# A change to a kernel

A Trainium2 kernel in Tile. Each change is traced through the code before it is run; then its result is given, and at the end why.

## The inputs

From the reference program:

~~~python
D_MODEL = 1024
BATCH = 1
SEQ = 1024
DEPTH = 2
N_EVEN = (DEPTH + 1) // 2
N_ODD = DEPTH // 2
LRU_WIDTH = D_MODEL // 2
LRU_HEADS = 8
LRU_HEAD_DIM = LRU_WIDTH // LRU_HEADS
LRU_CONV = 4
LRU_C = 8.0
LRU_MIN_RAD = 0.9
LRU_MAX_RAD = 0.999
SC_WIDTH = D_MODEL // 2
SC_CONV = 3
EVEN_IN = 2 * LRU_WIDTH + 3 * SC_WIDTH
SGU_WIDTH = D_MODEL // 2
SGU_HEADS = 8
SGU_HEAD_DIM = SGU_WIDTH // SGU_HEADS
CHUNK = 128
FOX_HEADS = 8
FOX_HEAD_DIM = 64
FOX_WIDTH = FOX_HEADS * FOX_HEAD_DIM
Q_BLOCK = 128
ODD_IN = 2 * SGU_WIDTH + 3 * FOX_WIDTH + FOX_HEADS
D_FF = 2816
FFN_CONV = 3
EPS = 1e-6
kernel_name = "hybrid_rglru_shortconv_sgu_fox_block"
_drawn_inputs = setup_inputs
def setup_inputs(seed: int = 0) -> dict:
    key = jax.random.key(seed)
    ks = jax.random.split(key, 32)
    f32 = jnp.float32
    def dense(k, shape, fan_in):
        return jax.random.normal(k, shape, f32) * fan_in ** -0.5
    def gain(k, shape):
        return 1.0 + 0.05 * jax.random.normal(k, shape, f32)
    def bias(k, shape):
        return 0.1 * jax.random.normal(k, shape, f32)
    a_c = jax.random.uniform(ks[9], (N_EVEN, LRU_WIDTH), f32, LRU_MIN_RAD, LRU_MAX_RAD)
    s_base = a_c ** (1.0 / LRU_C)
    lru_lambda = jnp.log(s_base) - jnp.log1p(-s_base)
    return {
        "x": jax.random.normal(ks[0], (BATCH, SEQ, D_MODEL), f32),
        "mix0_norm": gain(ks[1], (N_EVEN, D_MODEL)),
        "mix0_w_in": dense(ks[2], (N_EVEN, D_MODEL, EVEN_IN), D_MODEL),
        "lru_conv_w": dense(ks[3], (N_EVEN, LRU_CONV, LRU_WIDTH), LRU_CONV),
        "lru_conv_b": bias(ks[4], (N_EVEN, LRU_WIDTH)),
        "lru_wa": dense(ks[5], (N_EVEN, LRU_HEADS, LRU_HEAD_DIM, LRU_HEAD_DIM), LRU_HEAD_DIM),
        "lru_ba": bias(ks[6], (N_EVEN, LRU_WIDTH)),
        "lru_wx": dense(ks[7], (N_EVEN, LRU_HEADS, LRU_HEAD_DIM, LRU_HEAD_DIM), LRU_HEAD_DIM),
        "lru_bx": bias(ks[8], (N_EVEN, LRU_WIDTH)),
        "lru_lambda": lru_lambda,
        "sconv_w": dense(ks[10], (N_EVEN, SC_CONV, SC_WIDTH), SC_CONV),
        "sconv_b": bias(ks[11], (N_EVEN, SC_WIDTH)),
        "mix0_w_out": dense(ks[12], (N_EVEN, LRU_WIDTH + SC_WIDTH, D_MODEL), LRU_WIDTH + SC_WIDTH),
        "mix1_norm": gain(ks[13], (N_ODD, D_MODEL)),
        "mix1_w_in": dense(ks[14], (N_ODD, D_MODEL, ODD_IN), D_MODEL),
        "sgu_norm": gain(ks[15], (N_ODD, SGU_WIDTH)),
        "sgu_w": dense(ks[16], (N_ODD, SGU_HEADS, CHUNK, CHUNK), CHUNK),
        "sgu_b": 1.0 + bias(ks[17], (N_ODD, SGU_HEADS, CHUNK)),
        "fox_bf": bias(ks[18], (N_ODD, FOX_HEADS)),
        "mix1_w_out": dense(ks[19], (N_ODD, SGU_WIDTH + FOX_WIDTH, D_MODEL), SGU_WIDTH + FOX_WIDTH),
        "ffn_norm": gain(ks[20], (DEPTH, D_MODEL)),
        "ffn_up": dense(ks[21], (DEPTH, D_MODEL, 2 * D_FF), D_MODEL),
        "ffn_conv_w": dense(ks[22], (DEPTH, FFN_CONV, 2 * D_FF), FFN_CONV),
        "ffn_conv_b": bias(ks[23], (DEPTH, 2 * D_FF)),
        "ffn_down": dense(ks[24], (DEPTH, D_FF, D_MODEL), D_FF),
        "final_norm": gain(ks[25], (D_MODEL,)),
    }
def setup_inputs(seed=0):
    import zlib
    import numpy as np
    out = dict(_drawn_inputs(seed))
    spreads = {}
    factors = {'lru_ba': 6.802, 'lru_bx': 4.326, 'sgu_norm': 5.299, 'fox_bf': 4.769}
    for name, (base, spread) in spreads.items():
        noise = np.random.default_rng([zlib.crc32(name.encode()), seed]).standard_normal(out[name].shape)
        drawn = base * np.exp(spread * noise) if base else spread * noise
        out[name] = __import__('jax').numpy.asarray(drawn.astype(out[name].dtype))
    for name, factor in factors.items():
        out[name] = (out[name] * factor).astype(out[name].dtype)
    return out
~~~

## The kernel

This version passes the check below. Parts that the changes do not touch are left out, as marked.

~~~python
from contextlib import ExitStack
import concourse.bass as bass
import concourse.tile as tile
from concourse import mybir
from concourse.masks import make_identity
from concourse._compat import with_exitstack
F32 = mybir.dt.float32
F32R = mybir.dt.float32r
AF = mybir.ActivationFunctionType
ALU = mybir.AluOpType
AX = mybir.AxisListType
PSUM = bass.MemoryType.PSUM
DRAM = bass.MemoryType.DRAM
P = 128
T = 1024
H = 512
D = 1024
DC = 8
NH = 8
HD = 64
DFF = 2816
NF = DFF // P
EPS = 1e-6
LRU_C = 8.0
GROUPS = [3] * 6 + [4]
HALF = (slice(0, H), slice(H, T))
START = [(a[0], int(a[1])) for a in "r0 r1 s0 r2 s1 p0 r3 s2 p1 s3 p2 w0 p3".split()]
A_STEPS = ((), (0,), (1,), (2,), (3,), (4,), (5,), (6, 7))
def run(*gens):
    for g in gens:
        for _ in g:
            pass
def weave(main, n_main, fill, n_fill):
    done = 0
    for i, _ in enumerate(main):
        while done * n_main < (i + 1) * n_fill:
            if next(fill, 0) is None:
                done += 1
            else:
                done = n_fill
    run(fill)
class Weights:
    def __init__(self, nc, pool, plan):
        self.nc, self.pool, self.plan = nc, pool, plan
        self.raw, self.ready = [], []
        self.n_dma = self.n_conv = self.n_get = 0
    def _dma(self):
        while self.n_dma < min(self.n_conv + 3, len(self.plan)):
            key, ap = self.plan[self.n_dma]
            k, m = ap.shape[1], ap.shape[2]
            w = self.pool.tile([P, DC, P], F32, tag="wst", bufs=3, name=f"wst{self.n_dma}")
            self.nc.sync.dma_start(w[:, :k, :m], ap)
            self.raw.append((w, k, m))
            self.n_dma += 1
    def ahead(self, depth=3, eng=None):
        self._dma()
        while self.n_conv < min(self.n_get + depth, len(self.plan)):
            w, k, m = self.raw[self.n_conv]
            wh = self.pool.tile([P, DC, P], F32R, tag="wh", bufs=3, name=f"wh{self.n_conv}")
            wl = self.pool.tile([P, DC, P], F32R, tag="wl", bufs=3, name=f"wl{self.n_conv}")
            self.nc.scalar.copy(wh[:, :k, :m], w[:, :k, :m])
            (eng or self.nc.vector).tensor_tensor(
                wl[:, :k, :m], w[:, :k, :m], wh[:, :k, :m].bitcast(F32), op=ALU.subtract)
            self.ready.append((wh, wl))
            self.n_conv += 1
            self._dma()
    def get(self, key):
        assert self.plan[self.n_get][0] == key, (self.plan[self.n_get][0], key)
        self.ahead()
        r = self.ready[self.n_get]
        self.n_get += 1
        return r
@with_exitstack
def trunk(ctx: ExitStack, tc: tile.TileContext, x, mix0_norm, mix0_w_in, lru_conv_w, lru_conv_b,
# ... lines 75 to 81 left out
    def win(w, c0):
        return w[0, :, c0:c0 + P].rearrange("(k p) m -> p k m", p=P)
# ... lines 84 to 92 left out
        def up(f):
            for nm, off in (("g", 0), ("v", DFF)):
                c0 = off + f * P
                plan.append((f"{ly}{nm}{f}",
                             ffn_up[ly, :, c0:c0 + P].rearrange("(k p) m -> p k m", p=P)))
        def dn(h, f0, n):
            for oc in range(DC):
                plan.append((f"{ly}d{h}{f0}{oc}",
                             ffn_down[ly, f0 * P:(f0 + n) * P, oc * P:(oc + 1) * P]
                             .rearrange("(k p) m -> p k m", p=P)))
# ... lines 103 to 121 left out
        def p_sgu(c):
            plan.append((f"1g{c}", win(mix1_w_in, 512 + c * P)))
            plan.append((f"1u{c}", win(mix1_w_in, c * P)))
        def p_qkv(c):
            for i, nm in enumerate("qkv"):
                plan.append((f"1{nm}{c}", win(mix1_w_in, 1024 + 512 * i + c * P)))
# ... lines 128 to 137 left out
    cp = ctx.enter_context(tc.tile_pool(name="const", bufs=1))
    wpool = ctx.enter_context(tc.tile_pool(name="wp", bufs=1))
    tmp = ctx.enter_context(tc.tile_pool(name="tmp", bufs=1))
    big = ctx.enter_context(tc.tile_pool(name="big", bufs=2, space=PSUM))
    dram = ctx.enter_context(tc.tile_pool(name="dr", bufs=1, space=DRAM))
    W = Weights(nc, wpool, plan)
    def t4(name):
        return tmp.tile([P, T], F32, tag="t4", bufs=4, name=name)
    def t2(name):
        return tmp.tile([P, H], F32, tag="t2", bufs=4, name=name)
    def pbig(name):
        return big.tile([P, T], F32, tag="big", name=name)
    sml = {}
    def open_sml(name):
        sml["cm"] = tc.tile_pool(name=f"sml{name}", bufs=4, space=PSUM)
        sml["p"] = sml["cm"].__enter__()
    def close_sml():
        sml["cm"].__exit__(None, None, None)
    open_sml("a")
    def psml(name):
        return sml["p"].tile([P, H], F32, tag="sml", name=name)
    eps = cp.tile([P, 1], F32, name="eps")
    dve.memset(eps, EPS)
    junk = cp.tile([P, 1], F32, name="junk")
    act.activation(junk, eps, AF.Abs_reciprocal_sqrt)
    ident = cp.tile([P, P], F32, name="ident")
    make_identity(nc, ident)
    ones = cp.tile([P, P], F32, name="ones")
    pool.memset(ones, 1.0 / D)
    def load_rows(name, groups):
        n = sum(r for _, r in groups)
        raw = tmp.tile([P, P], F32, tag="praw", bufs=2, name=f"raw_{name}")
        at, offs = 0, []
        for ap, r in groups:
            nc.sync.dma_start(raw[at:at + r, :], ap)
            offs.append(at)
            at += r
        t = cp.tile([P, n], F32, name=f"par_{name}")
        return t, offs, raw, n
    def turn_rows(t, offs, raw, n):
        ps = psml("pt")
        pe.transpose(ps[:, :n], raw[:n, :], ident[:n, :n])
        dve.tensor_copy(t, ps[:, :n])
        return t
    def r1(ap):
        return ap.rearrange("a (c p) -> (a c) p", p=P)
    AH = cp.tile([P, DC, T], F32R, name="AH")
    AL = cp.tile([P, DC, T], F32R, name="AL")
    st = {"hT": None, "pool": None}
    def open_h(name):
        st["pool"] = tc.tile_pool(name=f"h_{name}", bufs=1, side="right")
        p = st["pool"].__enter__()
        st["hT"] = p.tile([P, DC, T], F32, name=f"hT_{name}")
    def close_h():
        st["pool"].__exit__(None, None, None)
        st["hT"] = None
    hdr = dram.tile([P, DC, T], F32, name="hdr")
    class Norm:
        def __init__(self, half, gcol, name):
            self.h, self.gcol, self.name = half, gcol, f"{name}{half}"
            self.hT = st["hT"]
            self.ss = None
        def sq(self, c):
            s = HALF[self.h]
            t = self.ss = (t2(f"ss_{self.name}") if c == 0 else self.ss)
            if c == 0:
                act.activation(t, self.hT[:, c, s], AF.Square)
            else:
                q = t2(f"sq_{self.name}{c}")
                act.activation(q, self.hT[:, c, s], AF.Square)
                dve.tensor_tensor(t, t, q, op=ALU.add)
        def rstd(self):
            ps = psml(f"ms_{self.name}")
            pe.matmul(ps, ones, self.ss, start=True, stop=True)
            r0, q = t2(f"r0_{self.name}"), t2(f"q_{self.name}")
            act.activation(r0, ps, AF.Abs_reciprocal_sqrt, bias=eps)
            dve.scalar_tensor_tensor(q, ps, EPS, r0, op0=ALU.add, op1=ALU.mult)
            dve.scalar_tensor_tensor(q, q, -0.5, r0, op0=ALU.mult, op1=ALU.mult)
            dve.scalar_tensor_tensor(r0, q, 1.5, r0, op0=ALU.add, op1=ALU.mult)
            self.r = r0
        def chunk(self, c):
            s = HALF[self.h]
            y = t2(f"y_{self.name}{c}")
            dve.scalar_tensor_tensor(y, self.hT[:, c, s], self.gcol(c), self.r,
                                     op0=ALU.mult, op1=ALU.mult)
            split(AH[:, c, s], AL[:, c, s], y, pool if c % 2 else dve)
        def rest(self):
            self.rstd()
            for c in range(DC):
                self.chunk(c)
    def rsqrt_set():
        act.activation(junk, eps, AF.Abs_reciprocal_sqrt)
    def split(h, l, src, eng=None):
        act.copy(h, src)
        (eng or dve).tensor_tensor(l, src, h.bitcast(F32), op=ALU.subtract)
    def proj_half(ps, w, s, hook=None):
        wh, wl = w
        for k in range(DC):
            for i, (a, b) in enumerate(((wh, AH), (wh, AL), (wl, AH))):
                pe.matmul(ps, a[:, k], b[:, k, s], start=(k == 0 and i == 0),
                          stop=(k == DC - 1 and i == 2))
            if k == 3 and hook is not None:
                hook()
    def proj(key):
        w = W.get(key)
        ps = pbig(key)
        for s in HALF:
            proj_half(ps[:, s], w, s)
        return ps
    def proj_two(k1, k2, hook=None, between=None):
        w1, w2 = W.get(k1), W.get(k2)
        p1, p2 = pbig(k1), pbig(k2)
        for h, s in enumerate(HALF):
            for p_, w in ((p1, w1), (p2, w2)):
                proj_half(p_[:, s], w, s, hook)
                hook = None
            if h == 0 and between is not None:
                between()
        return p1, p2
    def conv(dst, src, taps, bias):
        n = len(taps)
        act.activation(dst, src, AF.Identity, scale=taps[n - 1], bias=bias)
        for j in range(n - 2, -1, -1):
            dl = n - 1 - j
            dve.scalar_tensor_tensor(dst[:, dl:], src[:, :T - dl], taps[j], dst[:, dl:],
                                     op0=ALU.mult, op1=ALU.add)
    def cols(t, off, n=1):
        return lambda c: t[:, off + c:off + c + 1]
    order = [s for s in ("mix0", "ffn0", "mix1", "ffn1") if s in stages] + ["fin"]
    sp_cm = tc.tile_pool(name="start", bufs=1)
    spl = sp_cm.__enter__()
    g0 = spl.tile([P, D], F32, name="g0")
    xs_, last = [], {}
    class Start:
        def __init__(self, half):
            self.h = half
            self.ss = spl.tile([P, 4, 4], F32, name=f"sss{half}")
        def load(self, tt):
            xt = spl.tile([P, D], F32, tag="x", bufs=5, name=f"x{tt}")
            nc.sync.dma_start(xt, x[tt * P:(tt + 1) * P, :])
            xs_.append(xt)
        def root(self, tt):
            y = t4(f"xn{tt}")
            sm = self.ss[:, tt % 4]
            v, r, q = sm[:, 1:2], sm[:, 2:3], sm[:, 3:4]
            act.activation(y, xs_[tt], AF.Square, accum_out=sm[:, 0:1])
            dve.tensor_scalar(v, sm[:, 0:1], 1.0 / D, EPS, op0=ALU.mult, op1=ALU.add)
            act.activation(r, v, AF.Abs_reciprocal_sqrt)
            dve.tensor_tensor(q, v, r, op=ALU.mult)
            dve.scalar_tensor_tensor(q, q, -0.5, r, op0=ALU.mult, op1=ALU.mult)
            dve.scalar_tensor_tensor(r, q, 1.5, r, op0=ALU.add, op1=ALU.mult)
            return y, r
        def scale(self, tt, y, r):
            dve.scalar_tensor_tensor(y, xs_[tt], r, g0, op0=ALU.mult, op1=ALU.mult)
        def put(self, tt, y):
            for q_ in range(2):
                ps = psml(f"xp{tt}{q_}")
                for i in range(4):
                    c = 4 * q_ + i
                    pe.transpose(ps[:, i * P:(i + 1) * P], y[:, c * P:(c + 1) * P], ident)
                src = ps.rearrange("p (i t) -> p i t", i=4)
                dst = slice(4 * q_, 4 * q_ + 4), slice(tt * P, (tt + 1) * P)
                last["act"] = act.copy(AH[:, dst[0], dst[1]], src)
                last["dve"] = dve.tensor_tensor(
                    AL[:, dst[0], dst[1]], src, AH[:, dst[0], dst[1]].bitcast(F32),
                    op=ALU.subtract)
        def rest(self):
            t0 = 4 * self.h
            if self.h == 0:
                warm = psml("warm")
                for _ in range(12):
                    pe.matmul(warm[:, :P], ident, ident, start=True, stop=True)
            ys = {}
            for op, i in START:
                if op == "r":
                    ys[i] = self.root(t0 + i)
                elif op == "s":
                    self.scale(t0 + i, *ys[i])
                elif op == "p":
                    self.put(t0 + i, ys[i][0])
                elif self.h == 0:
                    W.ahead(1, pool)
            if self.h == 1:
                turn_rows(*par_rows)
                sp_cm.__exit__(None, None, None)
# ... lines 323 to 342 left out
        after = order[order.index(f"mix{ly}") + 1]
        open_h(f"o{ly}")
        hT = st["hT"]
        def residual(oc):
            if ly:
                return
            xc = t4(f"xc{oc}").rearrange("p (n c) -> p n c", n=DC)
            nc.sync.dma_start(xc, x[:, oc * P:(oc + 1) * P].rearrange("(n p) c -> p n c", p=P))
            for h in range(2):
                ps = psml(f"xr{oc}{h}")
                for i in range(4):
                    pe.transpose(ps[:, i * P:(i + 1) * P], xc[:, 4 * h + i], ident)
                act.copy(hT[:, oc, HALF[h]], ps)
# ... lines 356 to 385 left out
    def load_cw(ly):
        w = [ffn_conv_w[ly, k].rearrange("(c p) -> c p", p=P) for k in range(3)]
        b = ffn_conv_b[ly].rearrange("(c p) -> c p", p=P)
        rows = (load_rows(f"c{ly}0", [(w[0], 44), (w[1], 44)]),
                load_rows(f"c{ly}1", [(w[2], 44), (b, 44)]))
        def turn():
            cw[ly] = [turn_rows(*r) for r in rows]
        return turn
    def ffn(ly, norms):
        hT = st["hT"]
        after = order[order.index(f"ffn{ly}") + 1]
# ... lines 397 to 399 left out
        fp = tc.tile_pool(name=f"ffn{ly}", bufs=1)
        pl = fp.__enter__()
        def up_tail(f, pg, pv):
            g = t4(f"cg{ly}{f}")
            conv(g, pg, [t(f) for t in taps], bias(f))
            act.activation(g, g, AF.Silu)
            v = t4(f"cv{ly}{f}")
            conv(v, pv, [t(NF + f) for t in taps], bias(NF + f))
            dve.tensor_tensor(v, v, g, op=ALU.mult)
            ah = pl.tile([P, T], F32R, tag="ah", bufs=nbuf, name=f"ah{ly}{f}")
            al = pl.tile([P, T], F32R, tag="al", bufs=nbuf, name=f"al{ly}{f}")
            split(ah, al, v)
            return ah, al
        def up(f):
            if f == 0:
                pg, pv = proj_two(f"{ly}g{f}", f"{ly}v{f}", norms[1].rest)
            else:
                pg = proj(f"{ly}g{f}")
                pv = proj(f"{ly}v{f}")
            return up_tail(f, pg, pv)
        def down(h, tag, f0, a, oc):
            wh, wl = W.get(f"{ly}d{tag}{f0}{oc}")
            s = HALF[h]
            ps = psml(f"dp{ly}{f0}{h}{oc}")
            n = len(a)
            for k in range(n):
                ah, al = a[k]
                for i, (p_, q_) in enumerate(((wh, ah), (wh, al), (wl, ah))):
                    pe.matmul(ps, p_[:, k], q_[:, s], start=(k == 0 and i == 0),
                              stop=(k == n - 1 and i == 2))
            dve.tensor_tensor(hT[:, oc, s], ps, hT[:, oc, s], op=ALU.add)
        def down_both(f0, a, oc):
            wh, wl = W.get(f"{ly}dx{f0}{oc}")
            n = len(a)
            for h in range(2):
                s = HALF[h]
                ps = psml(f"dp{ly}{f0}{h}{oc}")
                for k in range(n):
                    ah, al = a[k]
                    for i, (p_, q_) in enumerate(((wh, ah), (wh, al), (wl, ah))):
                        pe.matmul(ps, p_[:, k], q_[:, s], start=(k == 0 and i == 0),
                                  stop=(k == n - 1 and i == 2))
                dve.tensor_tensor(hT[:, oc, s], ps, hT[:, oc, s], op=ALU.add)
        def finish(f0, a):
# ... lines 444 to 450 left out
            gf = pl.tile([P, D], F32, name="gf")
            nc.sync.dma_start(gf, final_norm.rearrange("(a d) -> a d", a=1).partition_broadcast(P))
            rsqrt_set()
            def residual(tt):
                r = t4(f"res{tt}")
                for q in range(2):
                    ps = psml(f"rt{tt}{q}")
                    for i in range(4):
                        pe.transpose(ps[:, i * P:(i + 1) * P],
                                     hT[:, 4 * q + i, tt * P:(tt + 1) * P], ident)
                    act.copy(r[:, HALF[q]], ps)
                return r
            def part(ps, tt, k0, k1):
                ts_ = slice(tt * P, (tt + 1) * P)
                for s in HALF:
                    for k in range(k0, k1):
                        (ah, al), (wh, wl) = a[k], ws[k]
                        for i, (p_, q_) in enumerate(((ah, wh), (al, wh), (ah, wl))):
                            pe.matmul(ps[:, s], p_[:, ts_], q_[:, s], start=(k == 0 and i == 0),
                                      stop=(k == n - 1 and i == 2), skip_group_check=True)
            def out_tile(tt, ps, r):
                o_ = t4(f"o{tt}")
                sm = pl.tile([P, 4], F32, tag="fsm", bufs=3, name=f"fsm{tt}")
# ... lines 474 to 526 left out
    def mix0(norms):
        pxa, pga = proj_two("0xa0", "0ga0", between=norms[1].rest)
        yp = tc.tile_pool(name="y0", bufs=1)
        ypl = yp.__enter__()
        Y = ypl.tile([P, DC, T], F32, name="Y0")
        lp = tc.tile_pool(name="l0", bufs=1)
        pl = lp.__enter__()
        small = pl.tile([P, 40], F32, name="lsm")
        lam = par[:, o_lam:o_lam + 4]
        al_, th, e, s_, s2, acc, sp4 = (small[:, 4 * i:4 * i + 4] for i in range(7))
# ... lines 537 to 542 left out
        for _ in range(4):
# ... lines 544 to 552 left out
        dve.tensor_tensor(acc, acc, s_, op=ALU.mult)
        dve.tensor_scalar(sp4, lam, -1.0, 0.0, op0=ALU.mult, op1=ALU.max)
        dve.scalar_tensor_tensor(sp4, acc, 2.0, sp4, op0=ALU.mult, op1=ALU.add)
        dve.tensor_scalar(sp4, sp4, LRU_C / 2, None, op0=ALU.mult)
        gw = []
        for nm, wsrc in (("a", lru_wa), ("x", lru_wx)):
# ... lines 559 to 564 left out
            h_ = pl.tile([P, 4, P], F32R, name=f"gwh{nm}")
            l_ = pl.tile([P, 4, P], F32R, name=f"gwl{nm}")
# ... lines 567 to 569 left out
        def lt(name, bufs=1, dt=F32):
            return pl.tile([P, T], dt, tag=name[:-1], bufs=bufs, name=name)
        def gate(name, w, c, xh, xl):
            out_ = []
            for hh, s in enumerate(HALF):
                ps = psml(f"{name}{hh}")
                for i, (a, b) in enumerate(((w[0], xh), (w[0], xl), (w[1], xh))):
                    pe.matmul(ps, a[:, c], b[:, s], start=i == 0, stop=i == 2)
                out_.append((ps, s))
            return out_
# ... lines 580 to 583 left out
        def y_put(c, h):
            split(AH[:, c, HALF[h]], AL[:, c, HALF[h]], Y[:, c, HALF[h]])
        for c in range(4):
# ... lines 587 to 622 left out
            if c == 3:
                for c_ in range(DC - 1):
                    y_put(c_, 0)
                for s in HALF:
                    dve.tensor_tensor(Y[:, 7, s], pbp[:, s], sc[:, s], op=ALU.mult)
                    if s is HALF[0]:
                        y_put(7, 0)
            else:
                dve.tensor_tensor(Y[:, 4 + c, :], pbp, sc, op=ALU.mult)
        lp.__exit__(None, None, None)
        r = out_proj(0, lambda: [y_put(c, 1) for c in range(DC)])
        yp.__exit__(None, None, None)
        return r
    def mix1(norms):
        norms[1].rest()
        close_h()
        close_sml()
        psf_pool = tc.tile_pool(name="psf", bufs=2, space=PSUM)
        ppt_pool = tc.tile_pool(name="ppt", bufs=1, space=PSUM)
        psf, ppt = psf_pool.__enter__(), ppt_pool.__enter__()
        lp = tc.tile_pool(name="l1", bufs=1)
        pl = lp.__enter__()
        def pfill(name):
            return psf.tile([P, H], F32, tag="pf", name=name)
        def half(key, w, s):
            ps = pfill(key)
            wh, wl = w
            for k in range(DC):
                for i, (a, b) in enumerate(((wh, AH), (wh, AL), (wl, AH))):
                    pe.matmul(ps, a[:, k], b[:, k, s], start=(k == 0 and i == 0),
                              stop=(k == DC - 1 and i == 2))
                if k in (3, 7):
                    yield ps
        fraw = pl.tile([P, DC, NH], F32, name="fraw")
        pool.dma_start(fraw, mix1_w_in[0, :, 2560:2568].rearrange("(k p) m -> p k m", p=P))
        fst = pl.tile([P, DC, 16], F32R, name="fst")
        split(fst[:, :, 0:8], fst[:, :, 8:16], fraw)
        bf = pl.tile([8, 1], F32, name="bf")
        pool.dma_start(bf, fox_bf.rearrange("a h -> h a"))
        sel = pl.tile([16, 8], F32, name="sel")
        dve.tensor_tensor(sel, ident[0:16, 0:8], ident[0:16, 8:16], op=ALU.add)
        cdr = dram.tile([NH, T], F32, name="cdr")
        ydr = dram.tile([P, DC, T], F32, name="ydr")
        lx, on8, cr = t4("lx"), t4("on8"), t4("cr")
        pool.memset(on8[:8], 1.0)
        for hh, s in enumerate(HALF):
            pf = pfill(f"f{hh}")
            for k in range(DC):
                for i, b in enumerate((AH, AL)):
                    pe.matmul(pf[0:16], fst[:, k], b[:, k, s], start=(k == 0 and i == 0),
                              stop=(k == DC - 1 and i == 1))
            rows = t2(f"frow{hh}")
            act.copy(rows[0:16], pf[0:16])
            pg = ppt.tile([P, H], F32, tag="acc", name=f"fl{hh}")
            pe.matmul(pg[0:8], sel, rows[0:16], start=True, stop=True)
            dve.tensor_scalar(lx[0:8, s], pg[0:8], bf, None, op0=ALU.add)
        act.activation(cr[0:8], lx[0:8], AF.Abs)
        act.activation(cr[0:8], cr[0:8], AF.Sigmoid)
        act.activation(cr[0:8], cr[0:8], AF.Ln)
        dve.scalar_tensor_tensor(lx[0:8], lx[0:8], 0.0, cr[0:8], op0=ALU.min, op1=ALU.add)
        dve.tensor_tensor_scan(cr[0:8], on8[0:8], lx[0:8], 0.0, op0=ALU.mult, op1=ALU.add)
        nc.sync.dma_start(cdr, cr[0:8])
        stk = {}
        def qkv(pr, first=False):
            e, o_ = 2 * pr, 2 * pr + 1
            for h_ in (e, o_):
                stk[h_] = [pl.tile([P, T], F32R, tag=t, bufs=3, name=f"{t}{h_}")
                           for t in ("qs", "kh")]
                stk[h_].append(pl.tile([P, DC, P], F32R, tag="vv", bufs=3, name=f"vv{h_}"))
                stk[h_].append(pl.tile([P, T], F32, tag="cb", bufs=2, name=f"cb{h_}"))
                nc.sync.dma_start(stk[h_][3], cdr[h_:h_ + 1, :].partition_broadcast(P))
            kl = pl.tile([P, T], F32R, tag="kl", bufs=2, name=f"kl{pr}")
            stk[e].append(kl[0:64])
            stk[o_].append(kl[64:128])
            lo, hi = slice(0, 64), slice(64, 128)
            def tail_q(ps, s):
                for h_, r, nr in ((e, lo, hi), (o_, hi, lo)):
                    q = stk[h_][0]
                    act.activation(q[r, s], ps[r], AF.Copy, scale=-(HD ** -0.5))
                    dve.scalar_tensor_tensor(q[nr, s], ps[r], -(HD ** -0.5), q[r, s].bitcast(F32),
                                             op0=ALU.mult, op1=ALU.subtract)
            def tail_k(ps, s):
                for h_, r, nr in ((e, lo, hi), (o_, hi, lo)):
                    k_ = stk[h_][1]
                    act.copy(k_[r, s], ps[r])
                    dve.tensor_tensor(kl[r, s], ps[r], k_[r, s].bitcast(F32), op=ALU.subtract)
                    pool.tensor_copy(k_[nr, s], k_[r, s].bitcast(F32))
            def tail_v(ps, s, hh):
                v = t2(f"v{pr}{hh}")
                act.copy(v, ps)
                pt = pfill(f"vt{pr}{hh}")
                for i in range(4):
                    pe.transpose(pt[:, i * P:(i + 1) * P], v[:, i * P:(i + 1) * P], ident)
                pv = pt.rearrange("p (n c) -> p n c", n=4)
                for h_, r in ((e, lo), (o_, hi)):
                    vv = stk[h_][2][:, 4 * hh:4 * hh + 4]
                    act.copy(vv[:, :, lo], pv[:, :, r])
                    dve.tensor_tensor(vv[:, :, hi], pv[:, :, r], vv[:, :, lo].bitcast(F32),
                                      op=ALU.subtract)
            def one(nm, w, hh):
                s = HALF[hh]
                for ps in half(f"1{nm}{pr}{hh}", w, s):
                    yield
                {"q": tail_q, "k": tail_k}[nm](ps, s) if nm != "v" else tail_v(ps, s, hh)
                yield
            if first:
                ws = [W.get(f"1{nm}{pr}") for nm in "qkv"]
                for hh in range(2):
                    for nm, w in zip("qkv", ws):
                        yield from one(nm, w, hh)
            else:
                for nm in "qkv":
                    w = W.get(f"1{nm}{pr}")
                    for hh in range(2):
                        yield from one(nm, w, hh)
        def attn(h_):
            qs, kh, vv, cb, kl = stk[h_]
            r0 = 64 * (h_ % 2)
            qr = qs[r0:r0 + 64]
            pts = {}
            def soft(j):
                n = (j + 1) * P
                q_ = slice(j * P, n)
                S = pbig(f"S{h_}{j}")
                for a in range(0, n, H):
                    b = min(a + H, n)
                    pe.matmul(S[:, a:b], qs[:, q_], kh[:, a:b], start=True, stop=False)
                    pe.matmul(S[:, a:b], qr[:, q_], kl[:, a:b], start=False, stop=True)
                cm = pl.tile([P, P], F32, tag="cm", bufs=2, name=f"cm{h_}{j}")
                pool.affine_select(cm, cb[:, q_], [[-1, P]], ALU.is_ge, 1e30, base=0,
                                   channel_multiplier=1)
                sm = pl.tile([P, 4], F32, tag="sm", bufs=4, name=f"sm{h_}{j}")
                Pt = t4(f"P{h_}{j}")
                if j:
                    dve.tensor_tensor_reduce(Pt[:, :j * P], cb[:, :j * P], S[:, :j * P], 1.0, 3e38,
                                             ALU.add, ALU.min, sm[:, 0:1])
                dve.tensor_tensor_reduce(Pt[:, q_], cm, S[:, q_], 1.0, sm[:, 0:1] if j else 3e38,
                                         ALU.add, ALU.min, sm[:, 1:2])
                act.activation(Pt[:, :n], Pt[:, :n], AF.Exp, bias=sm[:, 1:2], scale=-1.0,
                               accum_out=sm[:, 2:3])
                dve.reciprocal(sm[:, 3:4], sm[:, 2:3])
                dve.tensor_scalar(Pt[:, :n], Pt[:, :n], sm[:, 3:4], None, op0=ALU.mult)
                pts[j] = Pt
            def pv(g):
                j0, j1 = pts[2 * g], pts[2 * g + 1]
                acc = ppt.tile([P, H], F32, tag="acc", name=f"acc{h_}{g}")
                todo = None
                def mm(m, th, tl):
                    for i in range(2):
                        kb = 2 * m + i
                        c0 = P if kb == 2 * g + 1 else 0
                        w_ = 256 - c0
                        for z, t in enumerate((th, tl)):
                            pe.matmul(acc[:, c0:256], vv[:, kb], t[:, 256 * i:256 * i + w_],
                                      start=(kb == 0 and z == 0),
                                      stop=(kb == 2 * g + 1 and z == 1), skip_group_check=True)
                for m in range(g + 1):
                    pt = ppt.tile([P, H], F32, tag="pt", name=f"pt{h_}{g}{m}")
                    a = 0
                    for i in range(2):
                        kb = 2 * m + i
                        for src in ((j1,) if kb == 2 * g + 1 else (j0, j1)):
                            pe.transpose(pt[:, a:a + P], src[:, kb * P:(kb + 1) * P], ident)
                            a += P
                    th = pl.tile([P, H], F32R, tag="th", bufs=2, name=f"th{h_}{g}{m}")
                    tl = pl.tile([P, H], F32R, tag="tl", bufs=2, name=f"tl{h_}{g}{m}")
                    act.copy(th[:, :a], pt[:, :a])
                    dve.tensor_tensor(tl[:, :a], pt[:, :a], th[:, :a].bitcast(F32),
                                      op=ALU.subtract)
                    if todo is not None:
                        mm(*todo)
                    todo = (m, th, tl)
                    yield
                mm(*todo)
                yt = pl.tile([64, 256], F32, tag="yt", bufs=3, name=f"yt{h_}{g}")
                act.copy(yt, acc[64:128, :256])
                dve.tensor_tensor(yt, acc[0:64, :256], yt, op=ALU.add)
                nc.sync.dma_start(ydr[r0:r0 + 64, 4 + h_ // 2, 256 * g:256 * g + 256], yt)
            soft(0)
            yield
            soft(1)
            yield
            for g in range(4):
                if g < 3:
                    soft(2 * g + 2)
                    yield
                    soft(2 * g + 3)
                    yield
                yield from pv(g)
        def sgu(c):
            raw = t2(f"sw{c}")[:, :256].rearrange("p (e s) -> p e s", e=2)
            nc.sync.dma_start(raw, sgu_w[0, 2 * c:2 * c + 2].rearrange("e t s -> t e s"))
            gain = pl.tile([P, P], F32, tag="gain", name=f"gain{c}")
            nc.sync.dma_start(gain, sgu_norm[0:1, c * P:(c + 1) * P].partition_broadcast(P))
            pool.affine_select(raw, raw, [[0, 2], [-1, P]], ALU.is_ge, 0.0, base=0,
                               channel_multiplier=1)
            wth = pl.tile([P, 2, P], F32R, tag="wth", name=f"wth{c}")
            wtl = pl.tile([P, 2, P], F32R, tag="wtl", name=f"wtl{c}")
            pw = pfill(f"pw{c}")
            for e in range(2):
                pe.transpose(pw[:, e * P:(e + 1) * P], raw[:, e], ident)
            pw_ = pw[:, :256].rearrange("p (e s) -> p e s", e=2)
            act.copy(wth, pw_)
            dve.tensor_tensor(wtl, pw_, wth.bitcast(F32), op=ALU.subtract)
            yield
            sg = pl.tile([P, T], F32, tag="sg", name=f"sg{c}")
            gvh = pl.tile([P, T], F32R, tag="gvh", name=f"gvh{c}")
            gvl = pl.tile([P, T], F32R, tag="gvl", name=f"gvl{c}")
            w = W.get(f"1g{c}")
            for hh, s in enumerate(HALF):
                gz = t2(f"gz{c}{hh}")
                for ps in half(f"1g{c}{hh}", w, s):
                    yield
                act.activation(gz, ps, AF.Gelu_apprx_tanh)
                yield
                pt = pfill(f"gt{c}{hh}")
                for i in range(4):
                    pe.transpose(pt[:, i * P:(i + 1) * P], gz[:, i * P:(i + 1) * P], ident)
                sq = t2(f"gs{c}{hh}")
                act.activation(sq, pt, AF.Square)
                sm = pl.tile([P, 4, 8], F32, tag="gsm", bufs=2, name=f"gsm{c}{hh}")
                v, r, q = sm[:, 0], sm[:, 1], sm[:, 2]
                dve.tensor_reduce(v, sq.rearrange("p (n d) -> p n d", d=HD), axis=AX.X, op=ALU.add)
                dve.tensor_scalar(v, v, 1.0 / HD, EPS, op0=ALU.mult, op1=ALU.add)
# ... lines 847 to 851 left out
                dve.tensor_tensor(gv.rearrange("p (n d) -> p n d", d=HD),
                                  pt.rearrange("p (n d) -> p n d", d=HD),
                                  r.unsqueeze(2).broadcast_to([P, 8, HD]), op=ALU.mult)
                g3 = gv.rearrange("p (n d) -> p n d", n=4)
                dve.tensor_tensor(g3, g3, gain.unsqueeze(1).broadcast_to([P, 4, P]), op=ALU.mult)
                split(gvh[:, s], gvl[:, s], gv)
                yield
            g3h, g3l = (t.rearrange("p (n d) -> p n d", n=8) for t in (gvh, gvl))
            sg3 = sg.rearrange("p (n d) -> p n d", n=8)
            for e in range(2):
                d_ = slice(e * HD, (e + 1) * HD)
                pm = pfill(f"pm{c}{e}")
                for i, (a, b) in enumerate(((wth, g3h), (wth, g3l), (wtl, g3h))):
                    pe.matmul(pm, a[:, e], b[:, :, d_], start=i == 0, stop=i == 2)
                act.activation(sg3[:, :, d_], pm.rearrange("p (n d) -> p n d", d=HD), AF.Identity,
                               bias=par[:, o_gb + 2 * c + e:o_gb + 2 * c + e + 1])
                yield
            w = W.get(f"1u{c}")
            for hh, s in enumerate(HALF):
                for ps in half(f"1u{c}{hh}", w, s):
                    yield
                u = t2(f"u{c}{hh}")
                act.activation(u, ps, AF.Gelu_apprx_tanh)
                yield
                pt = pfill(f"mt{c}{hh}")
                for i in range(4):
                    n = 4 * hh + i
                    pe.transpose(pt[:, i * P:(i + 1) * P], sg[:, n * P:(n + 1) * P], ident)
                dve.tensor_tensor(u, pt, u, op=ALU.mult)
                nc.sync.dma_start(ydr[:, c, s], u)
                yield
        NA, NS, NQ = 18, 16, 18
        run(qkv(0, first=True))
        for pr in range(4):
            weave(attn(2 * pr), NA, sgu(pr), NS)
            if pr < 3:
                weave(attn(2 * pr + 1), NA, qkv(pr + 1), NQ)
            else:
                run(attn(2 * pr + 1))
        lp.__exit__(None, None, None)
        ppt_pool.__exit__(None, None, None)
        psf_pool.__exit__(None, None, None)
        open_sml("b")
        def y_half(h):
            for c in range(DC):
                y = t2(f"yr{h}{c}")
                nc.sync.dma_start(y, ydr[:, c, HALF[h]])
                split(AH[:, c, HALF[h]], AL[:, c, HALF[h]], y)
        y_half(0)
        return out_proj(1, lambda: y_half(1))
    for s_ in order[:-1]:
        if s_ == "mix0":
            norm = mix0(norm)
        elif s_ == "mix1":
            norm = mix1(norm)
        else:
            norm = ffn(int(s_[-1]), norm)
    close_h()
    close_sml()
_INS = ['x', 'mix0_norm', 'mix0_w_in', 'lru_conv_w', 'lru_conv_b', 'lru_wa', 'lru_ba', 'lru_wx',
        'lru_bx', 'lru_lambda', 'sconv_w', 'sconv_b', 'mix0_w_out', 'mix1_norm', 'mix1_w_in',
        'sgu_norm', 'sgu_w', 'sgu_b', 'fox_bf', 'mix1_w_out', 'ffn_norm', 'ffn_up', 'ffn_conv_w',
        'ffn_conv_b', 'ffn_down', 'final_norm']
_OUTS = [((1, 1024, 1024), 'float32')]
def kernel(**inputs):
# ... lines 917 to 923 left out
    for name in _INS:
        a = _np.ascontiguousarray(inputs[name])
        arrays[f"in_{name}_dram"] = a
        args.append(nc.dram_tensor(f"in_{name}_dram", a.shape, _mybir.dt.from_np(a.dtype), kind="ExternalInput").ap())
    for i, (shape, dtype) in enumerate(_OUTS):
        dt = _mybir.dt.from_np(_np.dtype(dtype))
        args.append(nc.dram_tensor(f"out_{i}_dram", shape, dt, kind="ExternalOutput").ap())
# ... lines 931 to 936 left out
~~~

## The check

Each version is built for the chip and then run in the instruction-level simulator with its race detector on. The run must end, and the outputs must be finite and agree with the reference within bounds. A version can fail by a data race, a semaphore race, a deadlock, NaN or inf, wrong values, a read of memory that it has not written, or a refusal by the build. The simulator fills memory that was never written with NaN and refuses most reads of bytes that still belong to an earlier tile. Tile gives a tile its slot at its first write; tiles of one tag take their slots in the order in which the code first writes them, while other ready work may be reordered; a deadlock over slots is found when the kernel is built.

## Change 1, to the kernel above

~~~diff
--- before.py
+++ after.py
@@ -30,15 +30,16 @@
     for g in gens:
         for _ in g:
             pass
-def weave(main, n_main, fill, n_fill):
+def weave(main, fill, pace):
     done = 0
-    for i, _ in enumerate(main):
-        while done * n_main < (i + 1) * n_fill:
-            if next(fill, 0) is None:
-                done += 1
-            else:
-                done = n_fill
-    run(fill)
+    for pos in main:
+        want = pace(pos)
+        while done < want and fill is not None:
+            if next(fill, "end") == "end":
+                fill = None
+            done += 1
+    if fill is not None:
+        run(fill)
 class Weights:
     def __init__(self, nc, pool, plan):
         self.nc, self.pool, self.plan = nc, pool, plan
@@ -636,14 +637,11 @@
     def mix1(norms):
         norms[1].rest()
         close_h()
-        close_sml()
-        psf_pool = tc.tile_pool(name="psf", bufs=2, space=PSUM)
-        ppt_pool = tc.tile_pool(name="ppt", bufs=1, space=PSUM)
-        psf, ppt = psf_pool.__enter__(), ppt_pool.__enter__()
         lp = tc.tile_pool(name="l1", bufs=1)
         pl = lp.__enter__()
-        def pfill(name):
-            return psf.tile([P, H], F32, tag="pf", name=name)
+        lp2 = tc.tile_pool(name="l1b", bufs=1)
+        pl2 = lp2.__enter__()
+        pfill = psml
         def half(key, w, s):
             ps = pfill(key)
             wh, wl = w
@@ -651,21 +649,22 @@
                 for i, (a, b) in enumerate(((wh, AH), (wh, AL), (wl, AH))):
                     pe.matmul(ps, a[:, k], b[:, k, s], start=(k == 0 and i == 0),
                               stop=(k == DC - 1 and i == 2))
-                if k in (3, 7):
-                    yield ps
-        fraw = pl.tile([P, DC, NH], F32, name="fraw")
+                yield ps
+        fraw = pl2.tile([P, DC, NH], F32, name="fraw")
         pool.dma_start(fraw, mix1_w_in[0, :, 2560:2568].rearrange("(k p) m -> p k m", p=P))
-        fst = pl.tile([P, DC, 16], F32R, name="fst")
+        fst = pl2.tile([P, DC, 16], F32R, name="fst")
         split(fst[:, :, 0:8], fst[:, :, 8:16], fraw)
-        bf = pl.tile([8, 1], F32, name="bf")
+        bf = pl2.tile([8, 1], F32, name="bf")
         pool.dma_start(bf, fox_bf.rearrange("a h -> h a"))
-        sel = pl.tile([16, 8], F32, name="sel")
+        sel = pl2.tile([16, 8], F32, name="sel")
         dve.tensor_tensor(sel, ident[0:16, 0:8], ident[0:16, 8:16], op=ALU.add)
         cdr = dram.tile([NH, T], F32, name="cdr")
         ydr = dram.tile([P, DC, T], F32, name="ydr")
         lx, on8, cr = t4("lx"), t4("on8"), t4("cr")
         pool.memset(on8[:8], 1.0)
-        for hh, s in enumerate(HALF):
+        f_rows = []
+        def f_half(hh):
+            s = HALF[hh]
             pf = pfill(f"f{hh}")
             for k in range(DC):
                 for i, b in enumerate((AH, AL)):
@@ -673,25 +672,31 @@
                               stop=(k == DC - 1 and i == 1))
             rows = t2(f"frow{hh}")
             act.copy(rows[0:16], pf[0:16])
-            pg = ppt.tile([P, H], F32, tag="acc", name=f"fl{hh}")
+            f_rows.append(rows)
+        def f_logit(hh):
+            s, rows = HALF[hh], f_rows[hh]
+            pg = psml(f"fl{hh}")
             pe.matmul(pg[0:8], sel, rows[0:16], start=True, stop=True)
             dve.tensor_scalar(lx[0:8, s], pg[0:8], bf, None, op0=ALU.add)
-        act.activation(cr[0:8], lx[0:8], AF.Abs)
-        act.activation(cr[0:8], cr[0:8], AF.Sigmoid)
-        act.activation(cr[0:8], cr[0:8], AF.Ln)
-        dve.scalar_tensor_tensor(lx[0:8], lx[0:8], 0.0, cr[0:8], op0=ALU.min, op1=ALU.add)
-        dve.tensor_tensor_scan(cr[0:8], on8[0:8], lx[0:8], 0.0, op0=ALU.mult, op1=ALU.add)
-        nc.sync.dma_start(cdr, cr[0:8])
+        def f_end():
+            act.activation(cr[0:8], lx[0:8], AF.Abs)
+            act.activation(cr[0:8], cr[0:8], AF.Sigmoid)
+            act.activation(cr[0:8], cr[0:8], AF.Ln)
+            dve.scalar_tensor_tensor(lx[0:8], lx[0:8], 0.0, cr[0:8], op0=ALU.min, op1=ALU.add)
+            dve.tensor_tensor_scan(cr[0:8], on8[0:8], lx[0:8], 0.0, op0=ALU.mult, op1=ALU.add)
+            nc.sync.dma_start(cdr, cr[0:8])
         stk = {}
         def qkv(pr, first=False):
             e, o_ = 2 * pr, 2 * pr + 1
+            late = pr % 2
             for h_ in (e, o_):
-                stk[h_] = [pl.tile([P, T], F32R, tag=t, bufs=3, name=f"{t}{h_}")
+                p_, n_ = (pl, 1) if late and h_ == o_ else (pl2, 2)
+                stk[h_] = [p_.tile([P, T], F32R, tag=t, bufs=n_, name=f"{t}{h_}")
                            for t in ("qs", "kh")]
-                stk[h_].append(pl.tile([P, DC, P], F32R, tag="vv", bufs=3, name=f"vv{h_}"))
-                stk[h_].append(pl.tile([P, T], F32, tag="cb", bufs=2, name=f"cb{h_}"))
+                stk[h_].append(p_.tile([P, DC, P], F32R, tag="vv", bufs=n_, name=f"vv{h_}"))
+                stk[h_].append(p_.tile([P, T], F32, tag="cb", bufs=1, name=f"cb{h_}"))
                 nc.sync.dma_start(stk[h_][3], cdr[h_:h_ + 1, :].partition_broadcast(P))
-            kl = pl.tile([P, T], F32R, tag="kl", bufs=2, name=f"kl{pr}")
+            kl = (pl if late else pl2).tile([P, T], F32R, tag="kl", bufs=1, name=f"kl{pr}")
             stk[e].append(kl[0:64])
             stk[o_].append(kl[64:128])
             lo, hi = slice(0, 64), slice(64, 128)
@@ -730,6 +735,13 @@
                 for hh in range(2):
                     for nm, w in zip("qkv", ws):
                         yield from one(nm, w, hh)
+                        if hh and nm == "q":
+                            f_half(0)
+                            f_half(1)
+                        elif hh and nm == "k":
+                            f_logit(0)
+                            f_logit(1)
+                            f_end()
             else:
                 for nm in "qkv":
                     w = W.get(f"1{nm}{pr}")
@@ -765,7 +777,7 @@
                 pts[j] = Pt
             def pv(g):
                 j0, j1 = pts[2 * g], pts[2 * g + 1]
-                acc = ppt.tile([P, H], F32, tag="acc", name=f"acc{h_}{g}")
+                acc = psml(f"acc{h_}{g}")
                 todo = None
                 def mm(m, th, tl):
                     for i in range(2):
@@ -777,7 +789,7 @@
                                       start=(kb == 0 and z == 0),
                                       stop=(kb == 2 * g + 1 and z == 1), skip_group_check=True)
                 for m in range(g + 1):
-                    pt = ppt.tile([P, H], F32, tag="pt", name=f"pt{h_}{g}{m}")
+                    pt = psml(f"pt{h_}{g}{m}")
                     a = 0
                     for i in range(2):
                         kb = 2 * m + i
@@ -798,26 +810,37 @@
                 act.copy(yt, acc[64:128, :256])
                 dve.tensor_tensor(yt, acc[0:64, :256], yt, op=ALU.add)
                 nc.sync.dma_start(ydr[r0:r0 + 64, 4 + h_ // 2, 256 * g:256 * g + 256], yt)
-            soft(0)
-            yield
-            soft(1)
-            yield
-            for g in range(4):
-                if g < 3:
+            return soft, pv
+        def chain(heads):
+            fs = None
+            for h_ in heads:
+                soft, pv = attn(h_)
+                soft(0)
+                yield h_ + 0.02
+                soft(1)
+                yield h_ + 0.04
+                if fs is not None:
+                    yield from at(fs[1](3), h_ + 0.05, 0.05)
+                for g in range(3):
                     soft(2 * g + 2)
-                    yield
+                    yield h_ + 0.2 + 0.25 * g
                     soft(2 * g + 3)
-                    yield
-                yield from pv(g)
+                    yield h_ + 0.25 + 0.25 * g
+                    yield from at(pv(g), h_ + 0.25 + 0.25 * g, 0.1)
+                fs = soft, pv
+            yield from at(fs[1](3), heads[-1] + 0.9, 0.1)
+        def at(gen, pos, span):
+            for i, _ in enumerate(gen):
+                yield pos + span * (i + 1) / 5
         def sgu(c):
             raw = t2(f"sw{c}")[:, :256].rearrange("p (e s) -> p e s", e=2)
             nc.sync.dma_start(raw, sgu_w[0, 2 * c:2 * c + 2].rearrange("e t s -> t e s"))
-            gain = pl.tile([P, P], F32, tag="gain", name=f"gain{c}")
+            gain = pl2.tile([P, P], F32, tag="gain", name=f"gain{c}")
             nc.sync.dma_start(gain, sgu_norm[0:1, c * P:(c + 1) * P].partition_broadcast(P))
             pool.affine_select(raw, raw, [[0, 2], [-1, P]], ALU.is_ge, 0.0, base=0,
                                channel_multiplier=1)
-            wth = pl.tile([P, 2, P], F32R, tag="wth", name=f"wth{c}")
-            wtl = pl.tile([P, 2, P], F32R, tag="wtl", name=f"wtl{c}")
+            wth = pl2.tile([P, 2, P], F32R, tag="wth", name=f"wth{c}")
+            wtl = pl2.tile([P, 2, P], F32R, tag="wtl", name=f"wtl{c}")
             pw = pfill(f"pw{c}")
             for e in range(2):
                 pe.transpose(pw[:, e * P:(e + 1) * P], raw[:, e], ident)
@@ -825,9 +848,9 @@
             act.copy(wth, pw_)
             dve.tensor_tensor(wtl, pw_, wth.bitcast(F32), op=ALU.subtract)
             yield
-            sg = pl.tile([P, T], F32, tag="sg", name=f"sg{c}")
-            gvh = pl.tile([P, T], F32R, tag="gvh", name=f"gvh{c}")
-            gvl = pl.tile([P, T], F32R, tag="gvl", name=f"gvl{c}")
+            sg = pl2.tile([P, T], F32, tag="sg", name=f"sg{c}")
+            gvh = pl2.tile([P, T], F32R, tag="gvh", name=f"gvh{c}")
+            gvl = pl2.tile([P, T], F32R, tag="gvl", name=f"gvl{c}")
             w = W.get(f"1g{c}")
             for hh, s in enumerate(HALF):
                 gz = t2(f"gz{c}{hh}")
@@ -840,7 +863,7 @@
                     pe.transpose(pt[:, i * P:(i + 1) * P], gz[:, i * P:(i + 1) * P], ident)
                 sq = t2(f"gs{c}{hh}")
                 act.activation(sq, pt, AF.Square)
-                sm = pl.tile([P, 4, 8], F32, tag="gsm", bufs=2, name=f"gsm{c}{hh}")
+                sm = pl2.tile([P, 4, 8], F32, tag="gsm", bufs=2, name=f"gsm{c}{hh}")
                 v, r, q = sm[:, 0], sm[:, 1], sm[:, 2]
                 dve.tensor_reduce(v, sq.rearrange("p (n d) -> p n d", d=HD), axis=AX.X, op=ALU.add)
                 dve.tensor_scalar(v, v, 1.0 / HD, EPS, op0=ALU.mult, op1=ALU.add)
@@ -880,18 +903,24 @@
                 dve.tensor_tensor(u, pt, u, op=ALU.mult)
                 nc.sync.dma_start(ydr[:, c, s], u)
                 yield
-        NA, NS, NQ = 18, 16, 18
+        def fill():
+            for pr in range(4):
+                yield from sgu(pr)
+                if pr < 3:
+                    yield from qkv(pr + 1)
         run(qkv(0, first=True))
-        for pr in range(4):
-            weave(attn(2 * pr), NA, sgu(pr), NS)
-            if pr < 3:
-                weave(attn(2 * pr + 1), NA, qkv(pr + 1), NQ)
-            else:
-                run(attn(2 * pr + 1))
+        NS, NQ = 39, 54
+        marks = [0, NS]
+        for pr in range(3):
+            marks += [(pr + 1) * (NS + NQ) + 12, (pr + 1) * (NS + NQ) + NS]
+        marks[-1] = 3 * (NS + NQ) + 12 + (NS - 12) // 2
+        marks.append(3 * (NS + NQ) + NS)
+        def pace(pos):
+            i = int(pos)
+            return marks[i] + (pos - i) * (marks[i + 1] - marks[i])
+        weave(chain(range(8)), fill(), pace)
+        lp2.__exit__(None, None, None)
         lp.__exit__(None, None, None)
-        ppt_pool.__exit__(None, None, None)
-        psf_pool.__exit__(None, None, None)
-        open_sml("b")
         def y_half(h):
             for c in range(DC):
                 y = t2(f"yr{h}{c}")
~~~

### Trace

1. Hunks in diff order.
   - `weave` takes `pace`, a target count per position. It touches no memory.
   - `mix1` head: `close_sml`, `psf` and `ppt` go, and `pfill = psml`, so tag "sml" (4 slots of one bank) stays open. A second pool, `l1b`/`pl2`, appears.
   - `half` yields at every k. `fraw`, `fst`, `bf` and `sel` move to `pl2`.
   - The forget-gate code becomes the functions `f_half`, `f_logit` and `f_end`. The write `nc.sync.dma_start(cdr, cr[0:8])` is now inside `f_end`.
   - `qkv`: tags qs, kh, vv, cb and kl are divided between `pl` and `pl2`, with cb at bufs=1 in each.
   - `qkv(first)` calls `f_half` after the second q, and `f_logit` and `f_end` after the second k.
   - `pv`: acc and pt come from `psml`. `attn` returns `soft, pv`, and `chain`/`at` drive them.
   - `sgu` tiles move to `pl2`.
   - The drive loop becomes `fill`, `marks` and `pace`. The pools close in the order lp2, lp, and `open_sml("b")` goes.

2. `weave`. Does `next(fill, "end") == "end"` misfire on a yielded value? `one` and `sgu` consume the `ps` that `half` yields and pass on a bare `yield`, so the values are None. `pace` at the last position: `heads[-1] + 0.9` plus 0.1·4/5 gives 7.98, so i = 7 and it reads `marks[8]`. Built up, marks = 0, 39, 105, 132, 198, 225, 291, 304, 318, which is nine entries. The index is in range.

3. PSUM count. `big` has bufs=2 of [128,1024] fp32, 4 KiB each, so 4 banks. `sml` has 4 banks. The total is 8 of 8, the same as the former 4 + 2 + 2. In one pv trip, acc takes one slot, pt one, and the fill's open `half` one, with a fourth left for a transposed tile. Each pt is released by its `act.copy` and subtract, which wait only for its own transposes. The matmul that first writes acc comes after th/tl exist. No cycle shows.

4. `out_proj` is partly left out; it runs at the end of `mix1` and calls `psml` through `sml["p"]`. That pool is now still pool "a" and is never closed in between, so the name resolves. The final `close_sml()` closes it once.

5. SBUF slots. Per partition the old pool had 3 × (qs 4 KiB + kh 4 KiB + vv 4 KiB), cb 2 × 4 KiB and kl 2 × 4 KiB. The new one has 2 + 1 of the first three, 1 + 1 of cb and 1 + 1 of kl. Growth is zero.

6. Slot order of qs in `pl2` (n = 2): heads 0, 1, 2, 4, 5, 6. Head 2 replaces head 0. `qkv(1)` begins at fill step 39, reached as pos passes 1. Its first q tail comes after eight k yields, step 47, at pos about 1 + 8/66 = 1.12. Head 0's `pv(3)` is traced at 1.06 to 1.09, and its `soft(7)` before 1. Head 5 replaces head 2: `qkv(2)` starts at step 132, pos 3, with tails near 3.12, and head 2's `pv(3)` lies before 3.1. Head 3 and head 7 use the single `pl` slot; `qkv(3)` at step 225 (pos 5) is after head 3 ended at about 4.09. These orders hold.

7. cb with bufs=1. Heads 0 and 1 share the one `pl2` slot. The cb1 DMA is traced right after cb0's, and it must wait for head 0's `soft(7)`. `chain` traces every `soft` of head 0 before `soft(0)` of head 1, so nothing in head 0 needs cb1. The DMA waits for a slot while other ready work goes on, so this gives a wait and no cycle. kl of pr 2 replaces kl of pr 0 in the same way, after head 1.

8. `cdr`: who writes those bytes before the first read? The old order was the top-level `nc.sync.dma_start(cdr, cr[0:8])`, then `run(qkv(0, first=True))`. In the new text the only write is in `f_end`. The only call of `f_end` is in the `if first` branch of `qkv`, under `elif hh and nm == "k"`.

9. By hand, `run(qkv(0, first=True))`. The generator body starts with `for h_ in (e, o_)`, h_ = 0: tiles qs0, kh0, vv0 and cb0, then `nc.sync.dma_start(stk[h_][3], cdr[h_:h_ + 1, :].partition_broadcast(P))`. This reads `cdr[0:1, :]`. h_ = 1 reads `cdr[1:2, :]`. Only afterwards come kl, the three `W.get` and the loop: hh = 0 with q, k, v (condition `hh` false), then hh = 1 q (`f_half` twice), hh = 1 k (`f_logit`, `f_end`). So the write to `cdr` is traced after six-odd projections, while both reads are traced at the generator's start.

10. Might the scheduler turn this around? Dependencies come from access history in traced order. At the cb0 DMA there is no earlier writer of `cdr`, so no read-after-write edge exists. The later write instead gets a write-after-read edge on the cb0 and cb1 reads. The cb0 read therefore precedes the write on every schedule.

11. Does the write-after-read edge add something worse? The cb1 read waits for the cb slot, that is for head 0's `soft(7)`. The `cdr` write then waits for the cb1 read. Head 0's work does not read `cdr` except through cb0, whose DMA needs no writer. No cycle closes there. Later reads of `cdr` (heads 2 to 7) follow the write and are sound.

12. Is there any other source of `cdr` bytes? It is a fresh `dram.tile([NH, T], F32, name="cdr")` in a bufs=1 pool, created in `mix1` and not touched elsewhere in the printed lines. Without a write, its bytes are the NaN fill, and the cb0 load would read them.

13. Remaining places. `f_half` reads AH/AL after `norms[1].rest()`, sound. `f_rows` keeps two t2 tiles of four until `f_logit`, with no t2 need between except any in the weight path, which uses its own tags. lx, on8 and cr are read last in `f_end`, before the Pt tiles need those slots. `psml` for `fl` writes rows 0:8 and only those are read. The operands keep their engines, and no GpSimd instruction gained a PSUM operand.

14. Weighing. The read of `cdr` before its only write is certain on every schedule and is the first fault met. The likely forms are a refused read of unwritten memory or NaN. The first names the fault itself. The forecast is failure by a read of memory that was never written.

Verdict before the run: it reads memory that it has not written, or goes out of bounds (chance of passing: 3 in 100).

### Result

The version produced NaN or inf.

~~~text
NonfiniteError: cdr_7060 has 131072 nan elements, 100%
~~~

## Trying a fix

Step 9 found it: the cb0 load reads `cdr[0:1, :]` before `f_end` writes it. Broadcast to 128 partitions, 1024 elements make the 131072 NaNs reported for `cdr_7060`. The two loads of the first pair must follow `f_end()`; later pairs already do.

~~~diff
--- before.py
+++ after.py
@@ -696,5 +696,6 @@
                 stk[h_].append(p_.tile([P, DC, P], F32R, tag="vv", bufs=n_, name=f"vv{h_}"))
                 stk[h_].append(p_.tile([P, T], F32, tag="cb", bufs=1, name=f"cb{h_}"))
-                nc.sync.dma_start(stk[h_][3], cdr[h_:h_ + 1, :].partition_broadcast(P))
+                if not first:
+                    nc.sync.dma_start(stk[h_][3], cdr[h_:h_ + 1, :].partition_broadcast(P))
             kl = (pl if late else pl2).tile([P, T], F32R, tag="kl", bufs=1, name=f"kl{pr}")
             stk[e].append(kl[0:64])
@@ -743,4 +744,6 @@
                             f_logit(1)
                             f_end()
+                            for h_ in (e, o_):
+                                nc.sync.dma_start(stk[h_][3], cdr[h_:h_ + 1, :].partition_broadcast(P))
             else:
                 for nm in "qkv":
~~~

Both first loads now follow the `cdr` write in program order, so each gets a read-after-write wait, and both still precede the first `soft`. No tile is added. The remaining risk is the single cb slot: cb1 must wait through head 0, and cb2 through head 1, while other loads pass them. Four shared PSUM slots could also hide a deadlock. Program order keeps at most three of them busy in the weave, so a pass is likely. Chance of passing: 77 in 100.

The patched version passed the check.

The pass confirms the order fault and the slot order of the cb tiles; the patched version was not run on a chip. The patch cures the fault and keeps both SBUF pools, the shared PSUM tag and the weave. It gives up nothing that was sound, since neither load could rightly start before `f_end()`. Both loads could also stand after `run(qkv(0, first=True))`, before the weave.

## Why change 1 failed

The deciding rule, from the code and Tile's dependency tracking, is that a read waits only for writes traced before it; a write traced later waits for the read instead. The earlier kernel had the `cdr` write at top level, ahead of `run(qkv(0, first=True))`, so program order protected every load. A chip would be harmed too: heads 0 and 1 would use whatever bytes lay in `cdr`.

The trace in hindsight. The forecast of a failure was right, though not the form it named. Steps 8 to 10 decided it.

Step 3: the `act.copy` and subtract "wait only for its own transposes": `th` and `tl` have bufs=2, so both also wait for the `mm` matmuls that read the tiles two earlier. Those matmuls are traced before, so no cycle follows.

Step 6: "`qkv(1)` begins at fill step 39" and its tail "step 47": `sgu`'s printed yields are 1 + 20 + 2 + 20 = 43 (a few lines left out), so at least 43 and 51. "`qkv(2)` starts at step 132" is at least 140; "`qkv(3)` at step 225" at least 237. By these counts the first tails come at positions of at least about 1.18 and 3.24, not "1.12" and "3.12". The slot orders still hold, and the patched version passed with them.

Step 9: "after six-odd projections" is loose: five half projections of q, k and v and the two of `f_half` precede `f_end`.

Step 13: "cr are read last in `f_end`, before the Pt tiles need those slots": in the failing version, by step 11, that DMA waits for cb1, hence for head 0's `soft(7)`, so cr keeps its slot past Pt's first needs. In the patched version the write no longer waits for these loads.

The result settles step 14's choice: NaN was reported, not a refused read.

To carry over. When a producer is moved, for example into a generator or function, run the code by hand to its new place and check that every read that needs its bytes, DMA loads at the head of the same generator included, is traced after the write.
